# A change to a kernel

A Trainium2 kernel in raw Bass. Each change is traced through the code before it is run; then its result is given, and at the end why.

## The inputs

From the reference program:

~~~python
D_MODEL = 1024
BATCH = 1
SEQ = 512
DEPTH = 2
CTX_LEN = 256
GRID_W = 64
N_BRANCH = 4
BRANCH_W = D_MODEL // N_BRANCH
MLA_HEADS = 4
MLA_NOPE = 64
MLA_ROPE = 32
MLA_V = 64
MLA_Q_LORA = 256
MLA_KV_LORA = 128
ML_HEADS = 4
ML_DH = 64
ML_CONV = 3
ML_CHUNK = 64
GLA_HEADS = 4
GLA_DK = 32
GLA_DV = 64
GLA_RANK = 16
GLA_TAU = 16.0
GLA_CHUNK = 64
DIFF_HEADS = 4
DIFF_DQK = 32
DIFF_DV = 64
ROPE_DIM = 32
ROPE_BASE = 10000.0
Q_BLOCK = 128
N_EXPERTS = 16
EC_CAPACITY = 2
EXPERT_FF = 1408
NEG_BIG = -1e30
EPS = 1e-6
MLA_COLS = (MLA_Q_LORA, MLA_KV_LORA, MLA_ROPE)
ML_COLS = (2 * ML_HEADS * ML_DH, ML_HEADS * ML_DH, ML_HEADS * ML_DH, 2 * ML_HEADS, 2 * ML_HEADS)
GLA_COLS = (GLA_HEADS * GLA_DK, GLA_HEADS * GLA_DK, GLA_HEADS * GLA_DV, GLA_HEADS * GLA_DV, 2 * GLA_RANK)
DIFF_COLS = (DIFF_HEADS * 2 * DIFF_DQK, DIFF_HEADS * 2 * DIFF_DQK, DIFF_HEADS * DIFF_DV)
MIXER_COLS = (sum(MLA_COLS), sum(ML_COLS), sum(GLA_COLS), sum(DIFF_COLS))
N_IN = sum(MIXER_COLS)
~~~

The reference program's inputs, by name, type and shape:

~~~text
x: float32 [1, 512, 1024]
c: float32 [1, 1024]
ctx: float32 [1, 256, 1024]
c_ctx: float32 [1024]
w_ada: float32 [2, 1024, 6144]
b_ada: float32 [2, 6144]
g_mix_pre: float32 [2, 1024]
g_mix_post: float32 [2, 1024]
g_ffn_pre: float32 [2, 1024]
g_ffn_post: float32 [2, 1024]
w_in: float32 [2, 1024, 3024]
g_q_lat: float32 [2, 256]
w_uq: float32 [2, 256, 384]
g_kv_lat: float32 [2, 128]
w_ukv: float32 [2, 128, 512]
w_conv: float32 [2, 3, 512]
b_conv: float32 [2, 512]
b_igate: float32 [2, 2, 4]
b_fgate: float32 [2, 2, 4]
g_mlstm_out: float32 [2, 256]
w_alpha2: float32 [2, 2, 16, 128]
b_alpha: float32 [2, 2, 128]
g_gla_out: float32 [2, 256]
diff_lambda: float32 [2, 4, 32]
g_diff_out: float32 [2, 256]
w_branch: float32 [2, 4, 256, 1024]
w_gate: float32 [2, 1024, 4096]
b_gate: float32 [2, 4096]
w_out: float32 [2, 1024, 1024]
w_router: float32 [2, 1024, 16]
w_e_gate: float32 [2, 16, 1024, 1408]
w_e_up: float32 [2, 16, 1024, 1408]
w_e_down: float32 [2, 16, 1408, 1024]
~~~

## The kernel

This version passes the check below. Parts that the changes do not touch are left out, as marked.

~~~python
import math
from contextlib import ExitStack
import numpy as np
import concourse.bass as bass
from concourse import mybir
F32 = mybir.dt.float32
ALU = mybir.AluOpType
AF = mybir.ActivationFunctionType
AX = mybir.AxisListType
P = 128
D = 1024
KD = D // P
CTX, LAT = 256, 512
T = CTX + LAT
NT = T // P
CT = CTX // P
DEPTH = 2
NE = 16
FF = 1408
NF = FF // P
CAP_L, CAP_C = 2 * LAT // NE, 2 * CTX // NE
CAPS = CAP_L + CAP_C
EPS = 1e-6
NEG_BIG = -1e30
SLOTS = 3
# ... lines 26 to 31 stand in the diff
    ada = [f"ada{q}" for q in range(ADA_FIRST, ADA_ALL)] if L == 0 else []
    return (["mla0"] + ada + ["ml0", "ml1", "mg00", "mg01", "gl0", "gl1", "mg10", "mg11", "df0", "df1"]
            + ["mg20", "mg21", "mg30", "mg31", "wo0", "wo1"])
PIECE = {(0, f"ada{_q}"): _q for _q in range(ADA_FIRST)}
N_IN, N_EXP = [ADA_FIRST], []
for _L in range(DEPTH):
# ... lines 38 to 44 stand in the diff
         ("g_diff", 2), ("w_router", 128), ("lam", 128), ("b_i", 1), ("b_f", 1),
         ("w_alpha", 256), ("w_uq", 768), ("w_ukv", 512)]
PK = {}
# ... lines 48 to 51 left out
PACK_W = _at
# ... lines 53 to 63 left out
def constants():
    c = np.zeros((P, CONST_W), np.float32)
    def put(name, a):
# ... lines 67 to 89 left out
        self.eng, self.sems, self.own = eng, sems, own
        self.n, self.k, self.per, self.e = {}, {}, {}, None
# ... lines 92 to 100 left out
    def nth(self, name, by=1):
        return self.value(name, by)
    def begin(self, e, per):
        self.e, self.per, self.k = e, per, {}
# ... lines 105 to 108 left out
def hybrid_layers(nc, I, out, stop=None):
    ctx = ExitStack()
    with ctx:
        def sb(name, cols):
            return ctx.enter_context(nc.sbuf_tensor(name, [P, cols], F32))
        X = sb("X", NT * D)[:, :].rearrange("p (t d) -> p t d", t=NT)
        HT = sb("HT", KD * T)[:, :].rearrange("p (k t) -> p k t", k=KD)
        YTr = sb("YT", 8 * T)[:, :]
        ring = sb("ring", SLOTS * SLOT)
        const = sb("const", CONST_W)
        packs = sb("pack", PACK_W)
        small = sb("small", 660 + KD * 32 + 96)
# ... lines 121 to 127 left out
        idx = ctx.enter_context(nc.sbuf_tensor("idx", [P, 2], mybir.dt.uint32))
# ... lines 129 to 133 left out
        psum = ctx.enter_context(nc.psum_tensor("psum", [P, 4096], F32))
        banks = [psum[:, i * 512:(i + 1) * 512] for i in range(8)]
# ... lines 136 to 138 left out
        def pk(name):
            s, w = PK[name]
            return packs[:, s:s + w]
# ... lines 142 to 154 stand in the diff
                l, p = divmod(int(name[3:]), PIECES_ADA)
                return 512, I["w_ada"][l, p]
            if name[:2] == "mg":
                c0 = int(name[2]) * D + int(name[3]) * 512
                return 512, I["w_gate"][L, :, c0:c0 + 512]
            if name[:2] == "wo":
                c0 = int(name[2]) * 512
                return 512, I["w_out"][L, :, c0:c0 + 512]
            i = ("mla0", "ml0", "ml1", "gl0", "gl1", "df0", "df1").index(name)
            c0 = sum(W_IN_SPLIT[:i])
            return W_IN_SPLIT[i], I["w_in"][L, :, c0:c0 + W_IN_SPLIT[i]]
        EXP_W = (512, 512, 512, 512, 384, 384)
        EXP_DOWN = (4, 4, 3)
        def slot(n, w=512, k=KD):
            s = (n % SLOTS) * SLOT
# ... lines 170 to 175 stand in the diff
            return 16 * (n // SLOTS + 1)
        marks = {}
        rings = {"a": [(0, (0, 1, 2, 6, 7))], "d": [(0, (3, 4, 5))], "g": [(0, (6, 7))], "t": [(0, (6, 7))]}
        def ring_bank(kind, n):
            start, of = [r for r in rings[kind] if r[0] <= n][-1]
            return banks[of[(n - start) % len(of)]]
        def score_bank(maps, i):
            if maps == 2:
                return psum[:, 0:2048].rearrange("p (m t) -> p m t", m=2)
            at = (0, 6)[i % 2]
            return psum[:, at * 512:at * 512 + T].unsqueeze(1)
        def segs(L, queries=False):
# ... lines 188 to 215 left out
        def area(start, cols):
            assert start + cols <= WORK_W, (start, cols)
            return work[:, start:start + cols]
        def views(spec):
            at, d = 0, {}
# ... lines 221 to 291 left out
        e_ys = area(7 * D, 1024)
        e_xs = area(14 * D, KD * CAPS).rearrange("p (k j) -> p k j", k=KD)
        e_hidT = area(14 * D + KD * CAPS, NF * CAPS).rearrange("p (f j) -> p f j", f=NF)
        xr = X.rearrange("p t d -> p (t d)")
        e_affT, e_wk, e_mk, e_cu = (xr[:, i * T:(i + 1) * T] for i in range(4))
        e_sel = xr[:, 0:NT * CAPS].rearrange("p (t j) -> p t j", t=NT)
        e_ta = xr[:, NT * CAPS:NT * (CAPS + 2)].rearrange("p (t c) -> p t c", t=NT)
# ... lines 299 to 304 stand in the diff
        n_xn = xr[:, 4096:6144].rearrange("p (j n) -> p j n", j=2)
        turns = list(range(CT, NT)) + list(range(CT))
        s_cs = small[:, 0:16].rearrange("p (k j) -> p k j", k=KD)
        s_sc = small[:, 660:660 + KD * 32].rearrange("p (k j) -> p k j", k=KD)
# ... lines 309 to 324 left out
        s_soft = small[:, 412:424].rearrange("p (i t) -> p i t", i=2)
        s_lat = small[:, 412:424].rearrange("p (i t) -> p i t", i=2)
        s_top = small[:, 424:488].rearrange("p (i c) -> p i c", i=8)
        s_cnt = small[:, 488:492]
# ... lines 329 to 335 stand in the diff
            return [(P, 0, n - 256)] + ([(64, n - 256, 256)] if n < 512 else [])
        block = ctx.enter_context(nc.Block())
# ... lines 338 to 340 left out
        def _(pe):
            c = Order(pe, sems, None)
            st = {"a": 0, "d": 0, "g": 0, "s": 0, "t": 0, "unit": 0}
            def job(kind):
                n = st[kind]
                start, of = rings[kind][-1]
                if n - start >= len(of):
                    pe.wait_ge(sems[kind + "_free"], n - len(of) + 1)
                st[kind] = n + 1
                return ring_bank(kind, n)
            def ring(kind, of):
# ... lines 352 to 358 left out
            def stir(kind, n):
                start, of = rings[kind][-1]
# ... lines 361 to 398 left out
            def ada_rows(q):
# ... lines 400 to 403 left out
                for k in range(KD):
                    at = 32 * (k % 4)
# ... lines 406 to 472 left out
                    pe.wait_ge(sems["pack_in"], PACK_ALL[0])
# ... lines 474 to 537 left out
                def turn(i, it):
                    pe.wait_ge(sems["att_p"], c.nth("att_p"))
                    if maps == 2:
                        pe.wait_ge(sems["att_a"], c.nth("att_a"))
                    keys = range(sum(n for _, n in key_pieces(it[1])) // P)
                    for first in range(0, len(keys), 4):
                        transpose_tiles("d", lambda t: p(it, i % 2)[:, t * P:(t + 1) * P], keys[first:first + 4])
                    marks[("T", L, maps, it)] = st["d"]
# ... lines 546 to 787 left out
            def moe(L):
                pe.wait_ge(sems["aff"], c.nth("aff"))
# ... lines 790 to 802 left out
                pe.wait_ge(sems["d_free"], st["d"])
                pe.wait_ge(sems["t_free"], st["t"])
# ... lines 805 to 824 stand in the diff
                    def wpiece(i):
                        n = n0 + i
                        pe.wait_ge(sems[f"w_in{n % SLOTS}"], (e * 3 + (n // SLOTS + 1)) * 16)
                    def gate_up(g):
                        for u in range(2):
# ... lines 830 to 908 stand in the diff
            for L in range(DEPTH):
                SEG, QS, QT = segs(L), segs(L, True), qtiles(L)
                if L:
                    pe.wait_ge(sems["pack_in"], PACK_ALL[L])
# ... lines 913 to 938 left out
        def _(act):
            c = Order(act, sems, "act_order")
            st = {"unit": 0}
            def do(*a, **kw):
                c.seq(act.activation(*a, **kw))
            def copy(dst, src):
                c.seq(act.activation(dst, src, AF.Copy))
# ... lines 946 to 1036 left out
                    act.wait_ge(sems["pack_in"], PACK_ALL[0])
# ... lines 1038 to 1218 left out
            def merge(L):
# ... lines 1220 to 1223 left out
                for x, t in enumerate(QT):
# ... lines 1225 to 1234 left out
                    act.wait_ge(sems["x_new"], c.nth("x_new"))
# ... lines 1236 to 1239 left out
            def rows(row):
# ... lines 1241 to 1247 left out
            def moe(L):
                act.wait_ge(sems["rt_max"], c.nth("rt_max"))
                do(e_aff[:, QT[0]:NT, :], e_aff[:, QT[0]:NT, :], AF.Exp)
                act.sem_inc(sems["rt_exp"], 1)
                cap = CAPS if len(QS) == 2 else CAP_L
# ... lines 1253 to 1262 stand in the diff
                def turned(g):
                    act.wait_ge(sems["hid_t"], c.nth("hid_t"))
# ... lines 1265 to 1285 stand in the diff
                    c.e = None
                c.finish_loop(NE)
                rows(e_row)
                n, more = len(QT), L + 1 < DEPTH
                order = turns if more else QT
                for x in range(n + 2 * more):
                    if x < n:
                        t = order[x]
                        act.wait_ge(sems[f"f_back{t}"], c.nth(f"f_back{t}", 16))
# ... lines 1295 to 1297 left out
                    if more and 1 <= x <= n:
                        act.wait_ge(sems["x_new"], c.nth("x_new"))
# ... lines 1300 to 1309 left out
            act.wait_ge(sems["const_in"], 16)
            act.wait_ge(sems["x_in"], 48)
            for L in range(DEPTH):
                SEG, QS, QT = segs(L), segs(L, True), qtiles(L)
                if L:
                    act.wait_ge(sems["pack_in"], PACK_ALL[L])
# ... lines 1316 to 1328 left out
                    act.wait_ge(sems["amod"], 1)
# ... lines 1330 to 1337 left out
        def _(dve):
            c = Order(dve, sems, "dve_order")
# ... lines 1340 to 1343 left out
            def tt(o_, a, b, op):
                S(dve.tensor_tensor(o_, a, b, op))
            def ts(o_, a, s1, op0, s2=None, op1=None):
                if op1 is None:
                    S(dve.tensor_scalar(o_, a, s1, None, op0))
                else:
                    S(dve.tensor_scalar(o_, a, s1, s2, op0, op1))
            def copy(o_, a):
                S(dve.tensor_copy(o_, a))
# ... lines 1353 to 1393 left out
                dve.sem_inc(sems["x_new"], 1)
# ... lines 1395 to 1752 left out
            def route(L):
# ... lines 1754 to 1766 left out
                dve.sem_inc(sems["aff"], 1)
# ... lines 1768 to 1772 left out
                for off, n in QS:
# ... lines 1774 to 1785 left out
                    one = ones[0:NE, 0:1].to_broadcast([NE, n])
# ... lines 1787 to 1796 left out
            def moe(L):
                route(L)
                t0, nq = QT[0], len(QT)
# ... lines 1800 to 1806 stand in the diff
                    for off, n in QS:
                        a, b = off // P, (off + n) // P
                        w0, cp = (0, CAP_L) if off else (CAP_L, CAP_C)
                        tt(e_sel[:, a:b, w0:w0 + cp], cc("iota")[:, 0:cp].unsqueeze(1).to_broadcast([P, b - a, cp]),
                           s_pc[:, 0, a:b].unsqueeze(2).to_broadcast([P, b - a, cp]), ALU.is_equal)
# ... lines 1812 to 1823 stand in the diff
                    for off, n in QS:
# ... lines 1825 to 1831 stand in the diff
                    dve.sem_inc(sems["xs"], 1)
                def hidden(g):
# ... lines 1834 to 1870 stand in the diff
                    c.e = None
                c.finish_loop(NE - 1)
                expert(NE - 1, True)
                diagonals(1, e_diag)
                n, more = len(QT), L + 1 < DEPTH
                if more:
                    dve.wait_ge(sems["pack_in"], PACK_ALL[L + 1])
# ... lines 1878 to 1880 left out
                dve.wait_ge(sems["grow"], c.nth("grow", len(QS)))
# ... lines 1882 to 1893 left out
            dve.wait_ge(sems["const_in"], 16)
            S(dve.memset(s_sc, 0.0))
            dve.sem_inc(sems["sc_zero"], 1)
            dve.wait_ge(sems["x_in"], 48)
            S(dve.memset(s_hs, 1.0))
            S(dve.memset(s_ms, 1.0))
            for L in range(DEPTH):
                SEG, QS, QT = segs(L), segs(L, True), qtiles(L)
                if L == 0:
                    dve.wait_ge(sems["pack_in"], 16)
# ... lines 1904 to 1907 left out
                    dve.sem_inc(sems["amod"], 1)
# ... lines 1909 to 1915 left out
                    dve.wait_ge(sems["const_in"], 32)
                    dve.wait_ge(sems["pack_in"], PACK_ALL[0])
# ... lines 1918 to 1924 left out
        def _(pool):
            c = Order(pool, sems, "pool_order")
            def moe(L):
# ... lines 1928 to 1938 left out
                    pool.wait_ge(sems["idx_next"], c.nth("idx_next"))
                    pool.nop(nofuse=True)
                    pool.indirect_dma_start(e_rows[0:cap, :], None, xn_rows[L][:, :],
                                            bass.IndirectOffsetOnAxis(idx[0:cap, 0:1], 0)).then_inc(sems["rows_in"], 16)
                def scatter():
                    pool.wait_ge(sems["idx_now"], c.nth("idx_now"))
                    pool.wait_ge(sems["ys_a"], c.nth("ys_a"))
                    pool.wait_ge(sems["ys_d"], c.nth("ys_d"))
                    pool.nop(nofuse=True)
                    pool.indirect_dma_start(f_rows[L][:, :], bass.IndirectOffsetOnAxis(idx[0:cap, 1:2], 0), e_ys[0:cap, :], None,
                                            compute_op=ALU.add).then_inc(sems["scat"], 16)
                    pool.wait_ge(sems["scat"], c.nth("scat", 16))
                    pool.sem_inc(sems["put"], 1)
                if L == 0:
                    pool.sem_inc(sems["put"], 1)
# ... lines 1954 to 1957 left out
                per = {"idx_next": 1, "rows_t": 1, "idx_now": 1, "ys_a": 1, "ys_d": 1, "scat": 16}
                with pool.Fori(0, NE - 1) as e:
                    c.begin(e, per)
                    pool.wait_ge(sems["rows_t"], c.nth("rows_t"))
# ... lines 1962 to 1971 left out
                        pool.wait_ge(sems["x_new"], NT + i + 1)
# ... lines 1973 to 1996 left out
        def need(eng, n):
            if n in piece_done:
# ... lines 1999 to 2008 stand in the diff
            sp.dma_start(const[:, 0:CONST_FIRST], I["const"][:, 0:CONST_FIRST]).then_inc(sems["const_in"], 16)
            sp.dma_start(packs[:, 0:PACK_FIRST], I["pack"][0][:, 0:PACK_FIRST]).then_inc(sems["pack_in"], 16)
            sp.dma_start(X[:, CT:NT, :], I["x"][0].rearrange("(t p) d -> p t d", p=P)).then_inc(sems["x_in"], 16)
            sp.dma_start(X[:, 0:CT, :], I["ctx"][0].rearrange("(t p) d -> p t d", p=P)).then_inc(sems["x_in"], 16)
# ... lines 2013 to 2019 stand in the diff
                else:
                    sp.dma_start(slot(n, w), src.rearrange("(k p) n -> p k n", p=P)).then_inc(w_in[n % SLOTS], 16)
            def stream_branch(L, n_, half):
                m = 2 * n_ + half
# ... lines 2024 to 2030 left out
            for L in range(DEPTH):
                for name in layer_pieces(L):
                    stream(L, name)
                    if name == "mla0" and L == 0:
                        sp.dma_start(packs[:, PACK_FIRST:], I["pack"][0][:, PACK_FIRST:]).then_inc(sems["pack_in"], 16)
                        sp.dma_start(const[:, CONST_FIRST:], I["const"][:, CONST_FIRST:]).then_inc(sems["const_in"], 16)
                    if name[:2] == "mg":
                        stream_branch(L, int(name[2]), int(name[3]))
                    if name == "wo0":
                        sp.wait_ge(sems["branch_done"], 4 * (L + 1))
                        if L == 0:
                            sp.dma_start(o_x[:, CT:NT, :], I["x"][0].rearrange("(t p) d -> p t d", p=P)).then_inc(sems["x_back"], 16)
                            sp.dma_start(o_x[:, 0:CT, :], I["ctx"][0].rearrange("(t p) d -> p t d", p=P)).then_inc(sems["x_back"], 16)
                        else:
                            sp.wait_ge(sems["x_saved"], 16 * (LAT // P))
                            sp.dma_start(o_x[:, CT:NT, :], x_rows.rearrange("(t p) d -> p t d", p=P)).then_inc(sems["x_back"], 16)
                n0 = N_EXP[L]
                def piece(e, i):
                    if i < 6:
                        s = (i // 2) * 512
                        src = I[("w_e_gate", "w_e_up")[i % 2]][L, e, s * D:(s + EXP_W[i]) * D].rearrange("(p x) -> p x", p=P)
                        sp.dma_start(run(n0 + i, KD * EXP_W[i]), src).then_inc(sems[f"w_in{(n0 + i) % SLOTS}"], 16)
                    else:
                        r = (i - 6) * 512
                        kk = EXP_DOWN[i - 6]
                        src = I["w_e_down"][L, e, r * D:(r + kk * P) * D].rearrange("(p x) -> p x", p=P)
                        sp.dma_start(run(n0 + i, kk * D), src).then_inc(sems[f"w_in{(n0 + i) % SLOTS}"], 16)
                def freed(e, i):
                    i -= SLOTS
# ... lines 2060 to 2081 stand in the diff
                sp.dma_start(out[0, i * P:(i + 1) * P, :], o_x[:, t, :]).then_inc(sems["out_done"], 16)
            sp.wait_ge(sems["out_done"], 16 * (LAT // P))
def key_pieces(t):
    return [(0, CTX)] if t < CT else [(0, 512), (512, T - 512)]
def ml_tiles(L, d, j):
    first = CT if L == DEPTH - 1 else 0
    if d == 0:
        ts = range(j, NT)
    elif j < CT:
        ts = list(range(0, j + 1)) + list(range(CT, NT))
    else:
        ts = range(CT, j + 1)
# ... lines 2094 to 2113 left out
def pack_layer(I, L):
    p = np.zeros((P, PACK_W), np.float32)
    def put(name, a):
# ... lines 2117 to 2139 left out
    L = w.shape[0]
# ... lines 2141 to 2152 left out
def column_pieces(w):
    L, E, d, f = w.shape
    rows = w.reshape(L, E, d // P, P, f)
    return np.concatenate([rows[..., s:s + 512].transpose(0, 1, 3, 2, 4).reshape(L, E, -1) for s in range(0, f, 512)], -1)
def row_pieces(w):
# ... lines 2158 to 2163 stand in the diff
    I = {k: np.ascontiguousarray(v) for k, v in inputs.items()}
    cs = np.stack([_cols(I["c"][0], 8), _cols(I["c_ctx"], 8)], -1).reshape(P, 16)
    arrays = {
        "x": I["x"], "ctx": I["ctx"], "cs": np.ascontiguousarray(cs), "const": constants(),
        "pack": np.stack([pack_layer(I, L) for L in range(DEPTH)]), "w_in": order_w_in(I["w_in"]),
    }
    for n in ("w_branch", "w_gate", "w_out"):
        arrays[n] = I[n]
# ... lines 2172 to 2179 stand in the diff
    hybrid_layers(nc, aps, out)
    r = run(nc, [{f"in_{n}": a for n, a in arrays.items()}], core_ids=[0])
    return r.results[0]["out_x"]
~~~

## The check

Each version is built for the chip and then run in the instruction-level simulator with its race detector on. The run must end, and the outputs must be finite and agree with the reference within bounds. A version can fail by a data race, a semaphore race, a deadlock, NaN or inf, wrong values, a read of memory that it has not written, or a refusal by the build. The simulator fills memory that was never written with NaN and refuses most reads of bytes that still belong to an earlier tile. The race detector takes semaphore waits and drains, with what follows from them, as order. Queue order serves between TensorE's matmuls and transposes, except in the row-tile case below; on another engine it does not order a compute instruction's write after an earlier compute instruction's read, whatever the distance. It also counts as data races, when nothing orders them, two engines on one PSUM bank and 32-partition quadrant, reads included; two matmuls from different row tiles of one tiling mode into one bank and quadrant; and two Pool instructions in which different Q7 cores both read or both write the same 16 partitions, the cores being counted from each operand's start partition. A wait on an engine's compute instruction covers its earlier compute instructions. Most reads of SBUF or PSUM bytes last written under another tensor's name are refused, padding included.

## Change 1, to the kernel above

~~~diff
--- before.py
+++ after.py
@@ -26,6 +26,15 @@
 SLOT = KD * 512
 PIECES_ADA = 12
 PIECES_EXP = 9
+SUBS = 4
+SUB = SLOTS * SLOT // SUBS
+PIECES_K = 12
+GU = (8, 6)
+YS = (4, 3)
+FF_HALF = FF // 2
+DOWN_K = ((3, 9, 4), (10, 0, 6), (1, 7, 2), (8, 5))
+LAT_AT = {3: 0, 9: 64, 4: 128, 10: 192, 0: 256, 6: 320, 1: 384, 7: 448, 2: 512, 8: 576, 5: 640}
+CTX_AT = {3: 704, 0: 736, 9: 768, 6: 800, 4: 832, 1: 864, 10: 896, 7: 928, 5: 960, 2: 992, 8: 1056}
 ADA_FIRST = 4
 ADA_ALL = DEPTH * PIECES_ADA
 def layer_pieces(L):
@@ -38,7 +47,7 @@
     for _i, _name in enumerate(layer_pieces(_L)):
         PIECE[_L, _name] = N_IN[_L] + _i
     N_EXP.append(N_IN[_L] + len(layer_pieces(_L)))
-    N_IN.append(N_EXP[_L] + PIECES_EXP * NE)
+    N_IN.append(N_EXP[_L])
 W_IN_SPLIT = (456, 512, 512, 304, 512, 512, 256)
 _PACK = [("g_mix_pre", 8), ("g_ffn_pre", 8), ("g_mix_post", 8), ("g_ffn_post", 8), ("b_ada", 48), ("b_gate", 32),
          ("g_q", 2), ("g_kv", 1), ("w_conv", 12), ("b_conv", 4), ("b_alpha", 2), ("g_ml", 2), ("g_gla", 2),
@@ -142,13 +151,13 @@
         ident, ones = cc("ident"), cc("ones")
         names = ["dve_order", "act_order", "pool_order", "a_done", "a_free", "d_done", "d_free", "x_free", "row_free", "pv_done",
                  "g_done", "g_free", "s_done", "s_free", "t_done", "t_free", "wbr0", "wbr1", "x_saved", "x_back", "ml_stored", "ml_bc0", "ml_bc1", "ml_bc2", "ml_bc3",
-                 "const_in", "pack_in", "x_in", "w_in0", "w_in1", "w_in2", "out_done", "x_new", "amod",
+                 "const_in", "pack_in", "x_in", "w_in0", "w_in1", "w_in2", "we_in0", "we_in1", "we_in2", "we_in3", "out_done", "x_new", "amod",
                  "silc", "sc_zero", "mod", "mrow", "ssq", "ms", "rt", "xn", "mla_q", "mla_c", "mla_kr", "mla_r", "mla_n", "mla_tm", "mla_kv", "mla_rope",
                  "att_max", "att_p", "att_a", "hs_ms", "hs_rt", "branch_done", "y_ready", "ml_raw", "ml_conv", "ml_qk", "ml_x",
                  "ml_l", "ml_m", "ml_e", "ml_rows", "ml_w", "ml_mask", "ml_s", "gl_in", "gl_x", "gl_l", "gl_g", "gl_e",
                  "gl_ops", "gl_att", "gl_state", "lam_p", "lam_e", "gate", "mg_sum", "yo", "diag", "grow",
                  "rt_max", "rt_exp", "aff", "pos", "sel", "chosen", "idx_next", "idx_now", "xn_stored", "zeros", "zeroed",
-                 "rows_in", "rows_t", "xs", "gu", "silu", "hid", "hid_t", "hid_f", "ys", "ys_a", "ys_d", "scat", "put"] + [f"f_back{t}" for t in range(NT)]
+                 "rows_in", "rows_t", "xs", "gu", "up", "silu", "hid", "hid_t", "hid_f", "ys", "ys_a", "ys_d", "scat", "put"] + [f"f_back{t}" for t in range(NT)]
         sems = {n: ctx.enter_context(nc.semaphore(n)) for n in names}
         def source(L, name):
             if name[:3] == "ada":
@@ -170,6 +179,9 @@
             return ring[:, s:s + k * w].rearrange("p (k n) -> p k n", k=k)
         def run(n, cols):
             s = (n % SLOTS) * SLOT
+            return ring[:, s:s + cols]
+        def sub(i, cols):
+            s = ((i + 2) % SUBS) * SUB
             return ring[:, s:s + cols]
         w_in = [sems[f"w_in{i}"] for i in range(SLOTS)]
         def landings(n):
@@ -299,6 +311,10 @@
         e_rows = xr[:, NT * (CAPS + 2):NT * (CAPS + 2) + D]
         e_hid = xr[:, 4 * T:4 * T + FF]
         e_sg = xr[:, 4 * T + FF:4 * T + FF + 1024].rearrange("p (b n) -> p b n", b=2)
+        k_hid = xr[:, 4 * T:4 * T + 2 * FF_HALF - 320]
+        k_sg = xr[:, 4 * T + 1088:4 * T + 2176]
+        k_hidT = area(14 * D + KD * CAPS, 1088)
+        k_cut = ((0, 0, 352), (1, 352, 704), (2, 704, 1088))
         e_row = xr[:, 0:2048].rearrange("p (j n) -> p j n", j=2)
         e_diag = xr[:, 2048:4096].rearrange("p (j k c) -> p j k c", j=2, k=KD)
         facc = YTr.rearrange("p (t d) -> p t d", t=NT)
@@ -329,7 +345,7 @@
         s_pc = small[:, 492:504].rearrange("p (i t) -> p i t", i=2)
         s_mrow = area(WORK_W - 1024, 1024).rearrange("p (b n) -> p b n", b=2)
         s_l = small[:, 512:640]
-        s_sel = small[:, 504:506]
+        s_sel = small[:, 504:508].rearrange("p (i g) -> p i g", i=2)
         def parts(n, cap):
             if cap != 64:
                 return [(cap, 0, n)]
@@ -805,20 +821,24 @@
                 cap = CAPS if len(QS) == 2 else CAP_L
                 two = cap == 64
                 n0 = N_EXP[L]
+                picked = banks[5][:, 0:4] if two else banks[7][:, 256:260]
+                turned = 2 if two else 3
                 def choose():
                     pe.wait_ge(sems["sel"], c.nth("sel"))
-                    for t in QT:
-                        ins = pe.matmul(banks[5][0:cap, 0:2], e_sel[:, t, 0:cap], e_ta[:, t, :], start=(t == QT[0]), stop=(t == QT[-1]))
-                    if two:
-                        for t in QT:
-                            ins = pe.matmul(banks[5][64:64 + cap, 0:2], e_sel[:, t, 0:cap], e_ta[:, t, :],
-                                            start=(t == QT[0]), stop=(t == QT[-1]))
+                    for t in range(CT, NT):
+                        for lo in (0, 64):
+                            ins = pe.matmul(picked[lo:lo + CAP_L, 0:2], e_sel[:, t, 0:CAP_L], e_ta[:, t, :],
+                                            start=(t == CT), stop=(t == NT - 1))
+                    for t in range(0 if two else CT):
+                        for q in range(4):
+                            ins = pe.matmul(picked[32 * q:32 * q + CAP_C, 2:4], e_sel[:, t, CAP_L:CAPS], e_ta[:, t, :],
+                                            start=(t == 0), stop=(t == CT - 1))
                     ins.then_inc(sems["chosen"], 1)
                 def turn_rows():
                     pe.wait_ge(sems["rows_in"], c.nth("rows_in", 16))
                     pe.nop(nofuse=True)
                     for k in range(KD):
-                        ins = pe.transpose(banks[2 + k // 4][:, (k % 4) * cap:(k % 4 + 1) * cap], e_rows[0:cap, k * P:(k + 1) * P],
+                        ins = pe.transpose(banks[turned + k // 4][:, (k % 4) * cap:(k % 4 + 1) * cap], e_rows[0:cap, k * P:(k + 1) * P],
                                            ident[0:cap, 0:cap])
                     ins.then_inc(sems["rows_t"], 1)
                 def expert(e, last):
@@ -830,79 +850,144 @@
                             wpiece(2 * g + u)
                             n = EXP_W[2 * g + u]
                             w = slot(n0 + 2 * g + u, n)
-                            for k in range(KD if two else 0):
+                            for k in range(KD):
                                 b = banks[(0, 2, 0)[g] + u]
                                 pe.matmul(b[0:64, 0:256], e_xs[:, k, 0:64], w[:, k, 0:256], start=(k == 0), stop=(k == KD - 1))
                                 ins = pe.matmul(b[64:128, 0:n - 256], e_xs[:, k, 0:64], w[:, k, 256:n],
                                                 start=(k == 0), stop=(k == KD - 1))
-                            for f in range(0 if two else n // P):
-                                b = banks[(0, 2, 0)[g] + u]
-                                for k in range(KD):
-                                    for half in range(2):
-                                        lo, c0 = 64 * half, f * P + 64 * half
-                                        ins = pe.matmul(b[lo:lo + 64, f * cap:(f + 1) * cap], w[:, k, c0:c0 + 64], e_xs[:, k, 0:cap],
-                                                        start=(k == 0), stop=(k == KD - 1))
                             ins.then_inc(sems["gu"], 1)
                     def turn_hidden(g):
                         pe.wait_ge(sems["hid"], c.nth("hid"))
                         pe.nop(nofuse=True)
                         b = banks[(4, 5, 4)[g]]
-                        for j in range(2 if two else 0):
+                        for j in range(2):
                             rows = P if 4 * g + 2 + j < NF else 64
                             ins = pe.transpose(b[:, j * P:j * P + rows], e_hid[0:rows, 512 * g + j * P:512 * g + (j + 1) * P],
                                                ident[0:rows, 0:rows])
                         ins.then_inc(sems["hid_t"], 1)
                     def down(i):
-                        if two or i == 2:
-                            pe.wait_ge(sems["hid_f"], c.nth("hid_f"))
+                        pe.wait_ge(sems["hid_f"], c.nth("hid_f"))
                         wpiece(6 + i)
                         kk = EXP_DOWN[i]
                         w = slot(n0 + 6 + i, 1024, kk)
                         for k in range(kk):
                             f = 4 * i + k
-                            at = 4 * i + ((0, 2, 1, 3)[k] if two else k)
+                            at = 4 * i + (0, 2, 1, 3)[k]
                             for half in range(2):
-                                lo = 64 * half if two else 0
-                                ins = pe.matmul(banks[6 + half][lo:lo + cap, :], e_hidT[:, at, 0:cap], w[:, k, half * 512:half * 512 + 512],
-                                                start=(f == 0), stop=(f == NF - 1))
+                                lo = 64 * half
+                                ins = pe.matmul(banks[6 + half][lo:lo + CAP_L, :], e_hidT[:, at, 0:CAP_L],
+                                                w[:, k, half * 512:half * 512 + 512], start=(f == 0), stop=(f == NF - 1))
                         ins.then_inc(sems["ys"], 1)
                     pe.wait_ge(sems["xs"], c.nth("xs"))
                     gate_up(0)
                     if not last:
                         choose()
                     gate_up(1)
-                    if two:
-                        turn_hidden(0)
-                    else:
-                        pe.wait_ge(sems["hid_f"], c.nth("hid_f"))
+                    turn_hidden(0)
                     gate_up(2)
                     if not last:
                         pe.wait_ge(sems["idx_next"], c.nth("idx_next"))
-                    if two:
-                        turn_hidden(1)
-                    else:
-                        pe.wait_ge(sems["hid_f"], c.nth("hid_f"))
+                    turn_hidden(1)
                     if not last:
                         turn_rows()
                     pe.wait_ge(sems["ys_a"], c.nth("ys_a"))
                     pe.wait_ge(sems["ys_d"], c.nth("ys_d"))
                     down(0)
-                    if two:
-                        turn_hidden(2)
+                    turn_hidden(2)
                     down(1)
                     down(2)
+                def expert_both(e, last):
+                    def wpiece(i):
+                        pe.wait_ge(sems[f"we_in{(i + 2) % SUBS}"], (e * 3 + (i // SUBS + 1)) * 16)
+                    def product(i, b):
+                        wpiece(i)
+                        w = sub(i, 2 * FF).rearrange("p (k n) -> p k n", k=2)
+                        for j in range(2):
+                            k = 2 * (i % 4) + j
+                            on = {"start": k == 0, "stop": k == KD - 1}
+                            for x, c0, c1 in k_cut[0:2]:
+                                for half in range(2):
+                                    lo = 64 * half
+                                    ins = pe.matmul(banks[b + x][lo:lo + CAP_L, 0:352], e_xs[:, k, 0:CAP_L],
+                                                    w[:, j, half * FF_HALF + c0:half * FF_HALF + c1], **on)
+                                if k == KD - 1 and b:
+                                    ins.then_inc(sems["up"], 1)
+                            for q in range(4):
+                                s = (q // 2) * FF_HALF + (q % 2) * 320
+                                ins = pe.matmul(banks[b + 2][32 * q:32 * q + CAP_C, 0:384], e_xs[:, k, CAP_L:CAPS],
+                                                w[:, j, s:s + 384], **on)
+                        ins.then_inc(sems["gu"], 1)
+                    def turn_hidden():
+                        def turn(b, at, hid, lo, hi, r0=0, r1=P):
+                            return pe.transpose(banks[b][0:hi - lo, at:at + r1 - r0], hid[r0:r1, lo:hi], ident[r0:r1, r0:r1])
+                        def turn_high(b, at, hid, lo, r0, r1):
+                            return pe.matmul(banks[b][64:128, at:at + r1 - r0], hid[r0:r1, lo:lo + 64], ident[r0:r1, r0:r1],
+                                             start=True, stop=True)
+                        lat, ctx_ = k_hid[:, 0:FF_HALF], k_hid[:, FF_HALF:FF_HALF + 384]
+                        pe.wait_ge(sems["hid"], c.nth("hid"))
+                        pe.nop(nofuse=True)
+                        turn(0, 0, lat, 0, 128)
+                        turn(0, 128, lat, 128, 256)
+                        turn(1, 128, lat, 256, 320, 0, 64)
+                        turn_high(1, 128, lat, 256, 64, P)
+                        pe.wait_ge(sems["hid"], c.nth("hid"))
+                        pe.nop(nofuse=True)
+                        turn(0, 256, lat, 320, 448)
+                        turn(0, 384, lat, 448, 576).then_inc(sems["hid_t"], 1)
+                        turn(1, 0, lat, 576, 704)
+                        pe.wait_ge(sems["hid"], c.nth("hid"))
+                        pe.nop(nofuse=True)
+                        turn(1, 192, ctx_, 0, 128)
+                        turn(1, 320, ctx_, 128, 256).then_inc(sems["hid_t"], 1)
+                        turn(2, 0, ctx_, 256, 320)
+                        turn_high(2, 32, ctx_, 320, 32, 64)
+                        turn_high(2, 96, ctx_, 320, 96, P)
+                        turn_high(2, 0, ctx_, 256, 64, 96).then_inc(sems["hid_t"], 1)
+                    def down(i):
+                        wpiece(2 * KD // 2 + i)
+                        w = sub(2 * KD // 2 + i, len(DOWN_K[i]) * D).rearrange("p (k n) -> p k n", n=D)
+                        for j, f in enumerate(DOWN_K[i]):
+                            on = {"start": (i, j) == (0, 0), "stop": f == DOWN_K[-1][-1]}
+                            for half in range(2):
+                                lo = 64 * half
+                                pe.matmul(banks[6][lo:lo + CAP_L, :], k_hidT[:, LAT_AT[f]:LAT_AT[f] + CAP_L],
+                                          w[:, j, half * 512:half * 512 + 512], **on)
+                        for j, f in enumerate(DOWN_K[i]):
+                            on = {"start": (i, j) == (0, 0), "stop": f == DOWN_K[-1][-1]}
+                            for q in range(4):
+                                ins = pe.matmul(banks[7][32 * q:32 * q + CAP_C, 0:256], k_hidT[:, CTX_AT[f]:CTX_AT[f] + CAP_C],
+                                                w[:, j, q * 256:q * 256 + 256], **on)
+                        ins.then_inc(sems["ys"], 1)
+                    pe.wait_ge(sems["xs"], c.nth("xs"))
+                    product(0, 0)
+                    if not last:
+                        choose()
+                    for i in range(1, 4):
+                        product(i, 0)
+                    for i in range(4, 8):
+                        product(i, 3)
+                    turn_hidden()
+                    if not last:
+                        pe.wait_ge(sems["idx_next"], c.nth("idx_next"))
+                        turn_rows()
+                    pe.wait_ge(sems["ys_a"], c.nth("ys_a"))
+                    pe.wait_ge(sems["ys_d"], c.nth("ys_d"))
+                    pe.wait_ge(sems["hid_f"], c.nth("hid_f", 3))
+                    for i in range(4):
+                        down(i)
                 choose()
                 stir_bank(banks[0], 14)
                 turn_rows()
                 stir_bank(banks[0], 5)
                 pe.wait_ge(sems["idx_next"], c.nth("idx_next"))
-                per = {"xs": 1, "sel": 1, "idx_next": 1, "rows_in": 16, "ys_a": 1, "ys_d": 1, "hid_f": 3} | ({"hid": 3} if two else {})
+                per = {"xs": 1, "sel": 1, "idx_next": 1, "rows_in": 16, "ys_a": 1, "ys_d": 1, "hid_f": 3, "hid": 3}
+                one = expert if two else expert_both
                 with pe.Fori(0, NE - 1) as e:
                     c.begin(e, per)
-                    expert(e, False)
+                    one(e, False)
                     c.e = None
                 c.finish_loop(NE - 1)
-                expert(NE - 1, True)
+                one(NE - 1, True)
                 pe.wait_ge(sems["ys_a"], c.nth("ys_a"))
                 pe.wait_ge(sems["ys_d"], c.nth("ys_d"))
             pe.wait_ge(sems["const_in"], 16)
@@ -1253,10 +1338,7 @@
                 def hidden(g):
                     act.wait_ge(sems["gu"], c.nth("gu"))
                     n = EXP_W[2 * g]
-                    if cap != 64:
-                        m = (n // P) * cap
-                        do(e_sg[:, g % 2, 0:m], banks[(0, 2, 0)[g]][:, 0:m], AF.Silu)
-                    for rows, c0, c1 in parts(n, cap) if cap == 64 else ():
+                    for rows, c0, c1 in parts(n, cap):
                         do(e_sg[0:rows, g % 2, c0:c1], banks[(0, 2, 0)[g]][0:rows, c0:c1], AF.Silu)
                     act.sem_inc(sems["silu"], 1)
                     c.nth("gu")
@@ -1265,21 +1347,35 @@
                     n = min(4, NF - 4 * g)
                     copy(e_hidT[:, 4 * g:4 * g + n, 0:cap], banks[(4, 5, 4)[g]][:, 0:n * cap].rearrange("p (f j) -> p f j", f=n))
                     act.sem_inc(sems["hid_f"], 1)
+                def hidden_both():
+                    act.wait_ge(sems["gu"], c.nth("gu", 4))
+                    for x, c0, c1 in k_cut:
+                        do(k_sg[:, c0:c1], banks[x][:, 0:c1 - c0], AF.Silu)
+                        act.sem_inc(sems["silu"], 1)
+                    c.nth("gu", 4)
+                    for x, c0, c1 in ((0, 0, 512), (1, 512, 960), (2, 960, 1088)):
+                        act.wait_ge(sems["hid_t"], c.nth("hid_t"))
+                        copy(k_hidT[:, c0:c1], banks[x][:, 0:c1 - c0])
+                        act.sem_inc(sems["hid_f"], 1)
                 def expert():
-                    hidden(0)
-                    hidden(1)
                     if cap == 64:
+                        hidden(0)
+                        hidden(1)
                         turned(0)
-                    hidden(2)
-                    if cap == 64:
+                        hidden(2)
                         turned(1)
                         turned(2)
+                    else:
+                        hidden_both()
                     act.wait_ge(sems["idx_now"], c.nth("idx_now"))
-                    act.wait_ge(sems["ys"], c.nth("ys", 3))
-                    do(e_ys[0:cap, 0:512], banks[6][0:cap, :], AF.Copy, scale=s_sel[0:cap, 1:2])
+                    act.wait_ge(sems["ys"], c.nth("ys", YS[L]))
+                    do(e_ys[0:CAP_L, 0:512], banks[6][0:CAP_L, :], AF.Copy, scale=s_sel[0:CAP_L, 1, 0:1])
+                    for q in range(2 if cap != 64 else 0):
+                        do(e_ys[CAP_L:CAPS, 256 * q:256 * q + 256], banks[7][32 * q:32 * q + CAP_C, 0:256], AF.Copy,
+                           scale=s_sel[32 * q:32 * q + CAP_C, 1, 1:2])
                     act.sem_inc(sems["ys_a"], 1)
                 act.sem_inc(sems["ys_a"], 1)
-                per = {"gu": 6, "idx_now": 1, "ys": 3, "act_order": 4 + 4 * (cap == 64)} | ({"hid_t": 3} if cap == 64 else {})
+                per = {"gu": GU[L], "idx_now": 1, "ys": YS[L], "act_order": 8 if cap == 64 else 9, "hid_t": 3}
                 with act.Fori(0, NE) as e:
                     c.begin(e, per)
                     expert()
@@ -1800,7 +1896,8 @@
                 S(dve.memset(e_sel, 0.0))
                 ts(e_ta[:, :, 0], cc("tokens"), -float(first_row[L]), ALU.add)
                 cap = CAPS if len(QS) == 2 else CAP_L
-                both = P if cap == 64 else cap
+                picked = banks[5][:, 0:4] if cap == 64 else banks[7][:, 256:260]
+                turned = 2 if cap == 64 else 3
                 def select(e):
                     copy(s_pc[:, 0, t0:NT], e_pos[:, t0:NT, bass.ds(e, 1)].squeeze(2))
                     copy(e_ta[:, t0:NT, 1], e_aff[:, t0:NT, bass.ds(e, 1)].squeeze(2))
@@ -1812,12 +1909,16 @@
                     dve.sem_inc(sems["sel"], 1)
                 def next_chosen():
                     dve.wait_ge(sems["chosen"], c.nth("chosen"))
-                    copy(idx[0:cap, 0:1], banks[5][0:cap, 0:1])
-                    copy(s_sel[0:both, 0:1], banks[5][0:both, 1:2])
+                    copy(idx[0:CAP_L, 0:1], picked[0:CAP_L, 0:1])
+                    if cap != 64:
+                        copy(idx[CAP_L:CAPS, 0:1], picked[CAP_L:CAPS, 2:3])
+                        copy(s_sel[:, 0, :], picked.rearrange("p (g c) -> p g c", g=2)[:, :, 1])
+                    else:
+                        copy(s_sel[:, 0, 0:1], picked[:, 1:2])
                     dve.sem_inc(sems["idx_next"], 1)
                 def now_chosen():
                     copy(idx[0:cap, 1:2], idx[0:cap, 0:1])
-                    copy(s_sel[0:both, 1:2], s_sel[0:both, 0:1])
+                    copy(s_sel[:, 1, 0:1 + (cap != 64)], s_sel[:, 0, 0:1 + (cap != 64)])
                     dve.sem_inc(sems["idx_now"], 1)
                 def tokens():
                     dve.wait_ge(sems["rows_t"], c.nth("rows_t"))
@@ -1825,7 +1926,7 @@
                         j, at, cp = (0, 0, CAP_L) if off else (1, CAP_L, CAP_C)
                         for q in range(2):
                             tt(e_xs[:, 4 * q:4 * q + 4, at:at + cp],
-                               banks[2 + q][:, 0:4 * cap].rearrange("p (k j) -> p k j", k=4)[:, :, at:at + cp],
+                               banks[turned + q][:, 0:4 * cap].rearrange("p (k j) -> p k j", k=4)[:, :, at:at + cp],
                                s_A[:, 1, j, 4 * q:4 * q + 4].unsqueeze(2).to_broadcast([P, 4, cp]), ALU.mult)
                         x = e_xs[:, :, at:at + cp]
                         tt(x, x, s_B[:, 1, j, :].unsqueeze(2).to_broadcast([P, KD, cp]), ALU.add)
@@ -1834,37 +1935,47 @@
                     dve.wait_ge(sems["silu"], c.nth("silu"))
                     dve.wait_ge(sems["gu"], c.nth("gu", 2))
                     n = EXP_W[2 * g]
-                    if cap != 64:
-                        f = n // P
-                        tt(e_hidT[:, 4 * g:4 * g + f, 0:cap], e_sg[:, g % 2, 0:f * cap].rearrange("p (f j) -> p f j", f=f),
-                           banks[(0, 2, 0)[g] + 1][:, 0:f * cap].rearrange("p (f j) -> p f j", f=f), ALU.mult)
-                        dve.sem_inc(sems["hid_f"], 1)
-                    for rows, c0, c1 in parts(n, cap) if cap == 64 else ():
+                    for rows, c0, c1 in parts(n, cap):
                         tt(e_hid[0:rows, 512 * g + c0:512 * g + c1], e_sg[0:rows, g % 2, c0:c1],
                            banks[(0, 2, 0)[g] + 1][0:rows, c0:c1], ALU.mult)
-                    if cap == 64:
+                    dve.sem_inc(sems["hid"], 1)
+                def hidden_both():
+                    for x, c0, c1 in k_cut:
+                        dve.wait_ge(sems["silu"], c.nth("silu"))
+                        if x < 2:
+                            dve.wait_ge(sems["up"], c.nth("up"))
+                        else:
+                            dve.wait_ge(sems["gu"], c.nth("gu", 8))
+                        tt(k_hid[:, c0:c1], k_sg[:, c0:c1], banks[3 + x][:, 0:c1 - c0], ALU.mult)
                         dve.sem_inc(sems["hid"], 1)
                 def expert(e, last):
                     if not last:
                         select(e + 1)
-                    hidden(0)
+                    if cap == 64:
+                        hidden(0)
                     dve.wait_ge(sems["put"], c.nth("put"))
                     now_chosen()
                     if not last:
                         next_chosen()
-                    hidden(1)
-                    hidden(2)
+                    if cap == 64:
+                        hidden(1)
+                        hidden(2)
+                    else:
+                        hidden_both()
                     if not last:
                         tokens()
-                    dve.wait_ge(sems["ys"], c.nth("ys", 3))
-                    ts(e_ys[0:cap, 512:1024], banks[7][both - cap:both, :], s_sel[both - cap:both, 1:2], ALU.mult)
+                    dve.wait_ge(sems["ys"], c.nth("ys", YS[L]))
+                    ts(e_ys[0:CAP_L, 512:1024], banks[7 if cap == 64 else 6][64:64 + CAP_L, :], s_sel[64:64 + CAP_L, 1, 0:1], ALU.mult)
+                    for q in range(2, 4 if cap != 64 else 2):
+                        ts(e_ys[CAP_L:CAPS, 256 * q:256 * q + 256], banks[7][32 * q:32 * q + CAP_C, 0:256],
+                           s_sel[32 * q:32 * q + CAP_C, 1, 1:2], ALU.mult)
                     dve.sem_inc(sems["ys_d"], 1)
                 select(0)
                 next_chosen()
                 tokens()
                 dve.sem_inc(sems["ys_d"], 1)
-                per = {"silu": 3, "gu": 6, "chosen": 1, "rows_t": 1, "ys": 3, "put": 1,
-                       "dve_order": 2 + len(QS) + 2 + 3 + (cap == 64) + 3 * len(QS) + 1 + 2}
+                per = {"silu": 3, "gu": GU[L], "chosen": 1, "rows_t": 1, "ys": YS[L], "put": 1, **({} if cap == 64 else {"up": 2}),
+                       "dve_order": 2 + len(QS) + 2 + 3 + (cap == 64) + 3 * len(QS) + 1 + 2 + 3 * (cap != 64)}
                 with dve.Fori(0, NE - 1) as e:
                     c.begin(e, per)
                     expert(e, False)
@@ -1999,10 +2110,7 @@
                 name, v = piece_done[n]
                 eng.wait_ge(sems[name], v)
             else:
-                L = max(L for L in range(DEPTH) if N_EXP[L] <= n)
-                i = n - (N_IN[L + 1] - SLOTS)
-                assert 0 <= i < SLOTS
-                eng.wait_ge(sems["ys"], (L + 1) * NE * 3 - (SLOTS - 1 - i))
+                raise KeyError(n)
         @block.sync
         def _(sp):
             sp.dma_start(s_cs, I["cs"].rearrange("p (k j) -> p k j", k=KD)).then_inc(sems["x_in"], 16)
@@ -2013,7 +2121,9 @@
             def stream(L, name):
                 n = PIECE[L, name]
                 w, src = source(L, name)
-                if n >= SLOTS:
+                if L and n < N_IN[L] + SLOTS:
+                    sp.wait_ge(sems["ys"], YS[0] * NE - (SLOTS - 1) + n - N_IN[L])
+                elif n >= SLOTS:
                     need(sp, n - SLOTS)
                 if name[:3] == "ada":
                     sp.dma_start(run(n, KD * w), src).then_inc(w_in[n % SLOTS], 16)
@@ -2060,22 +2170,51 @@
                     if i < 0:
                         i, e = i + PIECES_EXP, e - 1
                     if i < 6:
-                        sp.wait_ge(sems["gu"], e * 6 + (L * NE * 6 + i + 1))
+                        sp.wait_ge(sems["gu"], e * 6 + (L * NE * GU[0] + i + 1))
                     else:
-                        sp.wait_ge(sems["ys"], e * 3 + (L * NE * 3 + i - 6 + 1))
-                for i in range(PIECES_EXP):
-                    if i < SLOTS:
+                        sp.wait_ge(sems["ys"], e * 3 + (L * NE * YS[0] + i - 6 + 1))
+                def piece_both(e, i):
+                    if i < 8:
+                        cols, s = 2 * FF, (i % 4) * 2 * FF * P
+                        src = I[("w_e_gate", "w_e_up")[i // 4]]
+                    else:
+                        cols, s = len(DOWN_K[i - 8]) * D, 3 * (i - 8) * D * P
+                        src = I["w_e_down"]
+                    sp.dma_start(sub(i, cols), src[L, e, s:s + cols * P].rearrange("(p x) -> p x", p=P)
+                                 ).then_inc(sems[f"we_in{(i + 2) % SUBS}"], 16)
+                def freed_both(e, i):
+                    i -= SUBS
+                    if i < 0:
+                        sp.wait_ge(sems["ys"], (e - 1) * 4 + (i + 5))
+                    elif i < 8:
+                        sp.wait_ge(sems["gu"], e * 8 + (i + 1))
+                    else:
+                        sp.wait_ge(sems["ys"], e * 4 + (i - 8 + 1))
+                if L == 0:
+                    for i in range(SLOTS):
                         need(sp, n0 + i - SLOTS)
-                    else:
-                        freed(0, i)
-                    piece(0, i)
-                    if i == SLOTS - 1 and L + 1 < DEPTH:
-                        sp.wait_ge(sems["aff"], L + 1)
-                        sp.dma_start(packs[:, :], I["pack"][L + 1]).then_inc(sems["pack_in"], 16)
-                with sp.Fori(1, NE) as e:
+                    for i in range(PIECES_K):
+                        if i >= SUBS:
+                            freed_both(0, i)
+                        piece_both(0, i)
+                        if i == SUBS - 1:
+                            sp.wait_ge(sems["aff"], L + 1)
+                            sp.dma_start(packs[:, :], I["pack"][L + 1]).then_inc(sems["pack_in"], 16)
+                    with sp.Fori(1, NE) as e:
+                        for i in range(PIECES_K):
+                            freed_both(e, i)
+                            piece_both(e, i)
+                else:
                     for i in range(PIECES_EXP):
-                        freed(e, i)
-                        piece(e, i)
+                        if i < SLOTS:
+                            need(sp, n0 + i - SLOTS)
+                        else:
+                            freed(0, i)
+                        piece(0, i)
+                    with sp.Fori(1, NE) as e:
+                        for i in range(PIECES_EXP):
+                            freed(e, i)
+                            piece(e, i)
             last = sum(2 * len(qtiles(L)) for L in range(DEPTH)) - LAT // P
             for i, t in enumerate(range(CT, NT)):
                 sp.wait_ge(sems["x_new"], last + i + 1)
@@ -2158,6 +2297,15 @@
     L, E, f, d = w.shape
     return np.concatenate([w[:, :, r:r + 512].reshape(L, E, -1, P, d).transpose(0, 1, 3, 2, 4).reshape(L, E, -1)
                            for r in range(0, f, 512)], -1)
+def row_pairs(w):
+    E, d, f = w.shape
+    at = lambda a, b: list(range(a * P, b * P))
+    cols = (at(3, 5) + at(5, 6)[:64] + at(0, 3) + at(9, 11) + at(5, 6)[64:] + at(6, 9))
+    return w[:, :, cols].reshape(E, d // (2 * P), 2, P, f).transpose(0, 1, 3, 2, 4).reshape(E, -1)
+def row_triples(w):
+    E, f, d = w.shape
+    rows = w.reshape(E, NF, P, d)
+    return np.concatenate([rows[:, list(of)].transpose(0, 2, 1, 3).reshape(E, -1) for of in DOWN_K], -1)
 def kernel(**inputs):
     import concourse.bacc as bacc
     from concourse.bass_utils import run_bass_kernel_spmd as run
@@ -2172,8 +2320,8 @@
     arrays["w_ada"] = np.ascontiguousarray(
         I["w_ada"].reshape(DEPTH, KD, P, PIECES_ADA, 512).transpose(0, 3, 2, 1, 4).reshape(DEPTH, PIECES_ADA, P, KD * 512))
     for n in ("w_e_gate", "w_e_up"):
-        arrays[n] = column_pieces(I[n])
-    arrays["w_e_down"] = row_pieces(I["w_e_down"])
+        arrays[n] = np.concatenate([row_pairs(I[n][0])[None], column_pieces(I[n][1:])])
+    arrays["w_e_down"] = np.concatenate([row_triples(I["w_e_down"][0])[None], row_pieces(I["w_e_down"][1:])])
     nc = bacc.Bacc("TRN2", target_bir_lowering=False, num_devices=1)
     aps = {n: nc.dram_tensor(f"in_{n}", a.shape, F32, kind="ExternalInput").ap() for n, a in arrays.items()}
     out = nc.dram_tensor("out_x", (1, LAT, D), F32, kind="ExternalOutput").ap()
~~~

### Trace

1. The diff, hunk by hunk.
 - Constants: SUBS=4, SUB=3·4096/4=3072, PIECES_K=12, GU=(8,6), YS=(4,3), down order DOWN_K, column maps LAT_AT and CTX_AT.
 - `N_IN` no longer counts expert pieces.
 - Semaphores `we_in0..3` and `up` are added.
 - `sub(i, cols)` gives quarter slots of `ring`.
 - Views `k_hid`, `k_sg` on X and `k_hidT` on work; `s_sel` widens to 4 columns.
 - PE: `choose` writes `picked` (bank 7, columns 256:260, in layer 0). `turn_rows` uses banks 3 and 4 in layer 0. `expert_both` is new (banks 0 to 7).
 - ACT: `hidden_both`, new output copies, new `per`.
 - DVE: `next_chosen`, `now_chosen`, `hidden_both`, output products, new `per`.
 - `need` loses its expert branch.
 - SP: layer 1's first three pieces wait on `ys`; `piece_both` and `freed_both` are new.
 - Host: `row_pairs`, `row_triples`.

2. Sizes. Layer 0 has cap 96 (64 + 32) and runs `expert_both`; layer 1 has cap 64. A gate or up piece is 2·1408=2816 columns and a down piece at most 3·1024=3072, so both fit SUB. `k_hid` is X columns 3072..4159 (1088) and `k_sg` 4160..5247. `e_rows` ends at 6·98+1024=1612, and X has 6144. These are disjoint. `k_hidT` ends at 14336+768+1088=16192 against WORK_W, whose line is left out; it is 32 columns more than `e_hidT`. Nothing printed refuses it.

3. Do the loop counts match? ACT layer 0: 3 Silu + 3 copies + 1 + 2 = 9, as `per` says. DVE layer 0: select 4, next 3, now 2, hidden 3, tokens 6, outputs 1+2, which is 21; the formula gives 2+2+2+3+0+6+1+2+3=21. DVE layer 1: 3+2+2+4+3+1=15, and the formula gives 15. `gu` is 8 per expert, `up` 2 (only with b=3, x=0 and 1), `hid` 3, `hid_t` 3, `ys` 4. The counts close, so no deadlock comes from them.

4. Ring handling inside layer 0. Piece i sits at ((i+2)%4)·3072: pieces 0,4,8 at 6144; 1,5,9 at 9216; 2,6,10 at 0; 3,7,11 at 3072. `freed_both(e,0)` waits `ys` ≥ (e-1)·4+1, which is the expert's `down(0)`, the last reader of 6144. Piece 8 waits `gu` ≥ 8e+5, the reader of piece 4. The `we_in` waits are e·3+i//4+1 in units of 16, three landings per slot per expert. This closes. Before trip 0, `need` covers pieces 38, 39 and 40, that is all three old slots.

5. Handing the ring back to layer 1. N_IN[1] = 4+37 = 41, and the wait is `YS[0] * NE - (SLOTS - 1) + n - N_IN[L]`: 62, 63, 64 for n = 41, 42, 43. Piece 41 goes to slot 2 (8192 on), which lies over the quarters at 6144 and 9216, last read by `down(0)` and `down(1)` of expert 15 (ys 61 and 62); that is fine. Piece 42 is `ml0`, w=512, slot 0, columns 0..4095. Does ys 63 free all of it? `down(2)` (piece 10) read 0..3071 and gives 63. `down(3)` (piece 11) reads 3072..5119 and gives 64. So the DMA may write 3072..4095 while `down(3)` still reads f=8 there. No other wait stands between on SP: `stream` is printed. This is an SBUF race at the layer boundary. Piece 43 waits for 64 and is fine.

6. PSUM in `expert_both`, first trip. The gate goes into banks 0, 1, 2 and the up products into 3, 4, 5. ACT: `do(k_sg[:, c0:c1], banks[x][:, 0:c1 - c0], AF.Silu)` then `silu` +1, for x = 0, 1, 2. DVE for x=0 waits one `silu` and one `up`, writes `k_hid` 0..351 and increments `hid`. PE `turn_hidden` waits that first `hid` and issues `turn(0,0..)`, `turn(0,128..)`, then `turn(1, 128, lat, 256, 320, 0, 64)` and `turn_high(1, 128, ...)` into bank 1.
 Is ACT's Silu read of bank 1 (x=1) over by then? The first `hid` follows only the first `silu`, which covers Silu x=0. PE waits on nothing else of ACT between: the up products wait `we_in` only, and `ys_a` comes after `turn_hidden`. The second `silu` reaches PE only through the second `hid`, which PE waits after those two bank 1 writes. So PE writes bank 1 with no order against ACT's read of the same bank and quadrants. The Trainium skill's PSUM page makes that same-bank, same-quadrant pair a collision, and here the bytes overlap as well (Silu reads columns 0:352, the transposes write 128:192). This is a fault on trip 0, independent of timing if order is taken from waits.

7. The bank 2 part: `turn_high(2, 32, ctx_, 320, 32, 64)`, `(2, 96, ..., 96, P)`, `(2, 0, ..., 64, 96)`. Each is a K=32, M=64 matmul from partitions 32, 96 and 64, and each writes bank 2 partitions 64:128, back to back with no wait. These are different row tiles of one shape into one bank and the same quadrants. The skill's PSUM page says software must synchronise such row tiles, and queue order does not serve across them. This is a second data race in the same trip. The bank 1 pair differs: r 0..64 writes partitions 0:64 and r 64..128 writes 64:128, separate quadrants.

8. `choose` in layer 0 now writes bank 7 on all quadrants after `product(0, 0)`. From the second expert on, ACT may still read bank 7 quadrants 0 and 1 for the previous expert's output (`banks[7][32 * q:32 * q + CAP_C, 0:256]`, q = 0, 1). PE has waited `xs` and `sel`, both from DVE. DVE's own bank 7 reads come before `sel` in its stream, so they are covered. ACT's are not: `ys_a` is waited only after `turn_rows`, and the `put` wait that follows the scatter stands after `select` in DVE's order. Part of `select` is left out, but DVE's `per` names no ACT semaphore except `silu`, which precedes those reads. This is a further unordered pair.

9. Other reuse. `turn_rows` writes banks 3 and 4 after the third `hid`, so DVE's reads there are over. The next `product(0, 0)` writes banks 0 to 2 after `hid_f` 3, so ACT's copies are over. `down` writes banks 6 and 7 after `ys_a` and `ys_d`. These close.

10. Operand legality. Output starts are 0, 32, 64 or 96 with M of 32 or 64; free sizes are at most 512; the PSUM operands belong to PE, ACT and DVE. DVE products take `k_sg` from SBUF and one PSUM input. The copy `idx[64:96] <- picked[64:96]` keeps its partitions, and picked's quadrants hold the same ctx choice. ACT's q=1 copy reads partitions 32..63 and writes 64..95, starts that are multiples of 32. No printed line shows a refusal.

11. Weighing. The earliest fault is bank 1 in `turn_hidden` of layer 0's first expert (step 6), with the row-tile writes of step 7 after it in the same trip; the bank 7 pair and the ring hand-over come later. All lack an ordering wait on every schedule. No build refusal or deadlock was found ahead of them, so the forecast is a data race.

Verdict before the run: it fails with a data race (chance of passing: 4 in 100).

### Result

The version failed with a data race.

~~~text
PsumBankConflict: PSUM bank conflict (core 0): PE WRITE(psum) and the earlier Activation READ(psum) both use PSUM bank 1, partitions 0-31, and nothing orders them: the earlier instruction is Activation instruction #494 and engine PE is only synchronized with Activation instructions through #493.
Prior Instruction I-9750 : ACT Activation out=[dt.float32@X_set+4512:[[6144, 128], [1, 352]]] in=[dt.float32@psum_set+512:[[4096, 128], [1, 352]], 0, 1, 0] func=ActivationFunctionType.Silu  update:S[act_order]++1
Current Instruction I-4185 :  PE Matmult out=[dt.float32@psum_set+640:[[4096, 64], [1, 64]]] in=[dt.float32@const_set:[[1485, 64], [1, 64]], dt.float32@X_set+3328:[[6144, 64], [1, 64]]] start_tensor_calc=True stop_tensor_calc=True is_transpose=True tile_size=(64, 64) tile_position=(0, 0) 
~~~

## Trying a fix

Step 6 found it: the PE write is `turn(1, 128, lat, 256, 320, 0, 64)`, psum+640, and Activation #494 is the bank 1 Silu, with PE synchronized only through #493. Waiting for the second `hid` first supplies the order. Steps 5, 7 and 8 need separate cures.

~~~diff
--- before.py
+++ after.py
@@ -922,5 +922,5 @@
                             return pe.transpose(banks[b][0:hi - lo, at:at + r1 - r0], hid[r0:r1, lo:hi], ident[r0:r1, r0:r1])
                         def turn_high(b, at, hid, lo, r0, r1):
-                            return pe.matmul(banks[b][64:128, at:at + r1 - r0], hid[r0:r1, lo:lo + 64], ident[r0:r1, r0:r1],
+                            return pe.matmul(banks[b][64:128, at:at + r1 - r0], hid[:, lo:lo + 64], ident[:, r0:r1],
                                              start=True, stop=True)
                         lat, ctx_ = k_hid[:, 0:FF_HALF], k_hid[:, FF_HALF:FF_HALF + 384]
@@ -929,8 +929,8 @@
                         turn(0, 0, lat, 0, 128)
                         turn(0, 128, lat, 128, 256)
+                        pe.wait_ge(sems["hid"], c.nth("hid"))
+                        pe.nop(nofuse=True)
                         turn(1, 128, lat, 256, 320, 0, 64)
                         turn_high(1, 128, lat, 256, 64, P)
-                        pe.wait_ge(sems["hid"], c.nth("hid"))
-                        pe.nop(nofuse=True)
                         turn(0, 256, lat, 320, 448)
                         turn(0, 384, lat, 448, 576).then_inc(sems["hid_t"], 1)
@@ -961,4 +961,6 @@
                     pe.wait_ge(sems["xs"], c.nth("xs"))
                     product(0, 0)
+                    pe.wait_ge(sems["ys_a"], c.nth("ys_a"))
+                    pe.wait_ge(sems["ys_d"], c.nth("ys_d"))
                     if not last:
                         choose()
@@ -971,6 +973,4 @@
                         pe.wait_ge(sems["idx_next"], c.nth("idx_next"))
                         turn_rows()
-                    pe.wait_ge(sems["ys_a"], c.nth("ys_a"))
-                    pe.wait_ge(sems["ys_d"], c.nth("ys_d"))
                     pe.wait_ge(sems["hid_f"], c.nth("hid_f", 3))
                     for i in range(4):
@@ -2123,5 +2123,5 @@
                 w, src = source(L, name)
                 if L and n < N_IN[L] + SLOTS:
-                    sp.wait_ge(sems["ys"], YS[0] * NE - (SLOTS - 1) + n - N_IN[L])
+                    sp.wait_ge(sems["ys"], YS[0] * NE - 2 * (n == N_IN[L]))
                 elif n >= SLOTS:
                     need(sp, n - SLOTS)
~~~

The second `hid` follows Silu #494. `turn_high` contracts all 128 rows and picks its rows by `ident` columns, so no row tiles differ. `ys_a` and `ys_d` now precede `choose`, still once per expert, and depend on nothing PE does later. Pieces 41, 42 and 43 wait for 62, 64 and 64. The full-row contraction needs finite `k_hid`, which DVE fills. Left-out lines and the untried layer 0 numerics remain the main risk. Chance of passing: 71 in 100.

The patched version passed the check.

The run confirms the patched version as a whole, and it was not run on a chip. The bank 1 hunk cures the reported fault; no run tested the `turn_high`, `ys_a`/`ys_d` or ring hunks alone. PE gives up running `product(1, 0)` to `product(7, 3)` beside the previous expert's output copies. In the last expert, which skips `choose`, waiting that early is more order than needed.

## Why change 1 failed

The deciding rule, from the message and the Trainium skill's PSUM page: two engines may not be in one bank and quadrant together without an ordering wait. A `hid` stands only for the Silus that DVE had waited for when it raised it.

Before the change, layer 0 transposed no hidden rows. In layer 1 they go to banks 4 and 5, which no Silu reads, so as far as the Silus go one `hid` per group was enough.

By that page an overlap on a chip raises an error and returns wrong data. PE runs all the up products between the last gate `gu`, which releases the Silus, and this transpose, so overlap seems unlikely; no run shows whether a chip would meet it.

The trace in hindsight. Step 6 decided it and named the pair in the message. Two slips. In step 8, "Part of `select` is left out" is false: its lines are all printed, some of them in the diff, and none waits on ACT, so the step's conclusion stands. In step 10: "with M of 32 or 64"; `turn(0, 0, lat, 0, 128)` and `turn_rows` write 128 partitions, starting at 0, which is legal.

Of the faults named, the failing run settles step 6 alone. The other faults were not run by themselves, and the patched version has none of them. Step 7: every `turn_high` now contracts all 128 rows. Step 8: `ys_a` is now waited before `choose`. Step 5: the waits become 62, 64, 64 instead of 62, 63, 64. Step 2 left `WORK_W` open; `area` asserts that bound, and the failing run got past it into the simulator.

To carry over. When a producer signals in pieces, let each write into a reused PSUM bank and quadrant wait for a signal that follows the last reader there, that piece's signal or a later one; of another engine's readers, the first signal covers only those that its producer had waited for.
